# A change to a kernel

A Trainium2 kernel in Tile for eight cores. Each change is traced through the code before it is run; then its result is given, and at the end why.

## The inputs

From the reference program:

~~~python
D_MODEL = 1024
BATCH = 1
SEQ = 256
DEPTH = 2
CTX_LEN = 256
GRID_W = 64
N_MOD = 9
EPS = 1e-6
D_FF = 256 * (-(-(8 * D_MODEL // 3) // 256))
SSD_HEAD_DIM = 64
SSD_HEADS = D_MODEL // SSD_HEAD_DIM
SSD_INNER = SSD_HEADS * SSD_HEAD_DIM
SSD_GROUPS = 2
SSD_STATE = 128
SSD_CONV = 5
SSD_CHUNK = 128
CONV_DIM = SSD_INNER + 2 * SSD_GROUPS * SSD_STATE
POOL_WINDOWS = (2, 4, 8, 16)
N_POOL = len(POOL_WINDOWS)
POOL_WIDTH = D_MODEL
POOL_GROUP = POOL_WIDTH // N_POOL
MIX_A_WIDTH = SSD_INNER + POOL_WIDTH
IN_A = SSD_INNER + CONV_DIM + 2 * SSD_HEADS + POOL_WIDTH
NA_HEAD_DIM = 64
NA_HEADS = D_MODEL // NA_HEAD_DIM
NA_WIDTH = NA_HEADS * NA_HEAD_DIM
WIN_ROWS = 8
WIN_COLS = 16
COL_BLOCK = 16
COL_BAND = COL_BLOCK + WIN_COLS
N_EVEN = (DEPTH + 1) // 2
N_ODD = DEPTH // 2
kernel_name = 'hybrid_ssd_pool_natten_macaron_dit'
_drawn_inputs = setup_float32
def setup_float32(seed: int = 0) -> dict:
    key = jax.random.key(0)
    ks = jax.random.split(key, 26)
    f32 = jnp.float32
    D = D_MODEL
    def nrm(k, shape, scale):
        return jax.random.normal(k, shape, f32) * scale
    dt0 = jnp.exp(jax.random.uniform(ks[14], (N_EVEN, 2, SSD_HEADS), f32, math.log(1e-3), math.log(1e-1)))
    return {
        'x': nrm(ks[0], (BATCH, SEQ, D), 1.0),
        'c': nrm(ks[1], (BATCH, D), 1.0),
        'ctx': nrm(ks[2], (BATCH, CTX_LEN, D), 1.0),
        'c_ctx': nrm(ks[3], (D,), 1.0),
        'ada_w': nrm(ks[4], (DEPTH, D, N_MOD * D), D ** -0.5),
        'ada_b': nrm(ks[5], (DEPTH, N_MOD * D), 0.02),
        'norm_g': 1.0 + nrm(ks[6], (DEPTH, 3, D), 0.1),
        'ffn_w1': nrm(ks[7], (DEPTH, 2, D, D_FF), D ** -0.5),
        'ffn_w3': nrm(ks[8], (DEPTH, 2, D, D_FF), D ** -0.5),
        'ffn_w2': nrm(ks[9], (DEPTH, 2, D_FF, D), D_FF ** -0.5),
        'ssd_in_w': nrm(ks[10], (N_EVEN, D, IN_A), D ** -0.5),
        'ssd_conv_w': nrm(ks[11], (N_EVEN, SSD_CONV, CONV_DIM), SSD_CONV ** -0.5),
        'ssd_conv_b': nrm(ks[12], (N_EVEN, CONV_DIM), 0.02),
        'ssd_dt_bias': dt0 + jnp.log(-jnp.expm1(-dt0)),
        'ssd_a_log': jnp.log(jax.random.uniform(ks[13], (N_EVEN, 2, SSD_HEADS), f32, 1.0, 16.0)),
        'ssd_d': 1.0 + nrm(ks[15], (N_EVEN, SSD_HEADS), 0.1),
        'ssd_norm_g': 1.0 + nrm(ks[16], (N_EVEN, SSD_INNER), 0.1),
        'pool_w': nrm(ks[17], (N_EVEN, N_POOL, POOL_GROUP, POOL_GROUP), POOL_GROUP ** -0.5),
        'pool_scale': 1.0 + nrm(ks[18], (N_EVEN, POOL_WIDTH), 0.1),
        'mix_a_out_w': nrm(ks[19], (N_EVEN, MIX_A_WIDTH, D), MIX_A_WIDTH ** -0.5),
        'na_qkv_w': nrm(ks[20], (N_ODD, D, 3 * NA_WIDTH), D ** -0.5),
        'na_rpb': nrm(ks[21], (N_ODD, NA_HEADS, 2 * WIN_ROWS - 1, 2 * WIN_COLS - 1), 0.2),
        'na_out_w': nrm(ks[22], (N_ODD, NA_WIDTH, D), NA_WIDTH ** -0.5),
        'final_norm_g': 1.0 + nrm(ks[23], (D,), 0.1),
    }
def setup_float32(seed=0):
    import zlib
    import numpy as np
    out = dict(_drawn_inputs(seed))
    spreads = {}
    factors = {'ssd_conv_b': 7.458, 'ssd_d': 8.0, 'na_rpb': 5.56}
    for name, (base, spread) in spreads.items():
        noise = np.random.default_rng([zlib.crc32(name.encode()), seed]).standard_normal(out[name].shape)
        drawn = base * np.exp(spread * noise) if base else spread * noise
        out[name] = __import__('jax').numpy.asarray(drawn.astype(out[name].dtype))
    for name, factor in factors.items():
        out[name] = (out[name] * factor).astype(out[name].dtype)
    return out
def setup_inputs():
    return {k: jnp.asarray(v).astype(jnp.bfloat16) for k, v in setup_float32(0).items()}
~~~

## The kernel

This version passes the check below. Parts that the changes do not touch are left out, as marked.

~~~python
import numpy as np
import ml_dtypes
import concourse.bass as bass
from concourse import mybir
BF = mybir.dt.bfloat16
F32 = mybir.dt.float32
I32 = mybir.dt.int32
OP = mybir.AluOpType
AF = mybir.ActivationFunctionType
AX = mybir.AxisListType
W8 = ("core_a", "core_b", "hbm")
EPS = 1e-6
# ... lines 13 to 28 left out
def _consts():
# ... lines 30 to 43 left out
    cs = np.clip(qc - 8, 0, 48)
    kc = np.arange(64)[None, :]
    m = np.where((kc >= cs[:, None]) & (kc < cs[:, None] + 16), 0.0, NEG)
    parts.append(np.concatenate([m, m], 0))
    return np.concatenate(parts, 1).astype(ml_dtypes.bfloat16)
def _pool_mats():
    t = np.arange(256)
    out = np.zeros((4, 256, 256), np.float32)
    for g, w in enumerate((2, 4, 8, 16)):
# ... lines 53 to 58 left out
def kernel(tc, ins, outs):
    from contextlib import ExitStack
    with ExitStack() as es:
        _body(tc, ins, outs, es)
class _Model:
    XL = 150.0
    def __init__(self):
        self.eng = dict.fromkeys(("PE", "ACT", "DVE", "POOL"), 0.0)
        self.fin = {}
# ... lines 68 to 73 left out
    def pe_cost(self, t, cols, rows, floor):
        k = int((t + 8650.0) // 3413.333)
        def warm(j):
            return self.tick.get(j - 1, 0) >= 3060
        c = cols * (0.833 if not warm(k) else 0.513 if warm(k - 1) else 0.427)
        self.tick[k] = self.tick.get(k, 0) + cols * rows / 128.0
        return max(c, floor)
    def when(self, name, e):
        t = self.fin.get(name, 0.0)
        return t + (0.0 if e == "PE" and self.by.get(name) == "PE" else self.XL)
    def record(self, e, op, out, srcs, extra):
# ... lines 85 to 94 left out
        t = max(t, self.fin.get("slot" + out.name, 0.0))
        psum = any("PSUM" in str(x.space) for x in srcs)
        if e == "PE":
            cols = n
            if any("float32" in str(x.dtype) for x in srcs):
                cols *= 4
            t = max(t, self.read.get(out.name, -self.XL) + self.XL)
# ... lines 102 to 108 stand in the diff
        elif e == "DVE":
            half = not psum and all("float32" not in str(x.dtype) for x in list(srcs) + [out])
            if n <= 16:
                c = 75
            elif op in ("tensor_scalar", "tensor_copy") and not psum:
# ... lines 114 to 122 left out
        self.fin[out.name] = max(self.fin.get(out.name, 0.0), t)
        self.by[out.name] = e
        for x in srcs:
            self.use[x.name] = max(self.use.get(x.name, 0.0), t)
            if e != "PE":
                self.read[x.name] = max(self.read.get(x.name, 0.0), t)
    def exchange(self, dst, src, ns):
        t = max(self.eng["POOL"], self.fin.get(src.name, 0.0)) + 500.0
        t = max(t, self.dma) + ns
        self.dma = t
        self.fin[dst.name] = t + 250.0
        self.by[dst.name] = "DMA"
class _Eng:
    def __init__(self, real, e, model):
        self.__dict__.update(real=real, e=e, model=model)
    def __getattr__(self, op):
# ... lines 139 to 141 left out
        def call(*a, **kw):
            r = f(*a, **kw)
            out = kw.get("out", a[0] if a else None)
            vals = list(a[1:] if "out" not in kw else a) + [v for k, v in kw.items() if k != "out"]
            srcs = [x for x in vals if hasattr(x, "name") and hasattr(x, "space")]
            extra = a[2] if op == "activation" and len(a) > 2 else None
            self.model.record(self.e, op, out, srcs, extra)
# ... lines 149 to 152 left out
class _Sched:
    def __init__(self, model):
        self.m = model
        self.tasks = []
        self.ev = set()
        self.idle = None
    def add(self, gen, prio, *deps):
        self.tasks.append([gen, prio, deps])
    def post(self, name):
        self.ev.add(name)
    def ready(self, deps):
        t = 0.0
        for d in deps:
            if isinstance(d, str):
                if d not in self.ev:
# ... lines 168 to 178 left out
    def run(self):
        while self.tasks:
            now = self.m.eng["PE"]
            best = None
            for k in self.tasks:
                r = self.ready(k[2])
                if r is not None:
                    key = (max(r, now + 40.0), k[1])
                    if best is None or key < best[0]:
                        best = (key, k)
            assert best is not None, "all tasks blocked"
            k = best[1]
            if self.idle is not None and best[0][0] - now > 400.0:
# ... lines 192 to 198 left out
def _body(tc, ins, outs, es):
    nc = tc.nc
    mdl = _Model()
    V, A, T, G = [
        _Eng(x, e, mdl) for x, e in ((nc.vector, "DVE"), (nc.scalar, "ACT"), (nc.tensor, "PE"), (nc.gpsimd, "POOL"))
    ]
    S = nc.sync
# ... lines 206 to 211 left out
    sch = _Sched(mdl)
# ... lines 213 to 215 left out
    hold = set()
# ... lines 217 to 222 left out
    def W(shape, dt, name):
        return wp.tile(shape, dt, name=name, tag=name)
    def B(shape, dt, tag, bufs=1):
        return slot(ap.tile(shape, dt, name=tag, tag=tag, bufs=bufs), tag, bufs)
# ... lines 227 to 233 left out
    sch.banks = free_banks
    def PM(dt=F32):
        f = free_banks()
        assert f, "no bank to write to"
        u, k = min(f)
        t = pmm.tile([128, 512 if dt == F32 else 1024], dt, name="mm", tag=f"mm{k}")
        if banks[k] is not None:
            mdl.fin["slot" + t.name] = u + 150.0
        banks[k] = t.name
        return t
    def PS(dt=F32):
        return slot(psm.tile([128, 512 if dt == F32 else 1024], dt, name="sm", tag="sm"), "sm", 2)
# ... lines 246 to 272 left out
    qkv = inw[:, :, 0:384]
    now = outw[:, 0, :]
    pT = outw[:, 1:3, :].rearrange("p h (k q) -> p h k q", k=4)
# ... lines 276 to 280 left out
    warm = W([128, 2], F32, "warm")
    V.memset(warm[:], 0.0)
    S.dma_start(out=crow[0:1, :], in_=ins["c"][:, :])
    A.dma_start(out=crow[1:2, :], in_=ins["c_ctx"][:].unsqueeze(0))
    S.dma_start(out=xin["c"][:], in_=ins["ctx"][0].rearrange("(c p) d -> p c d", p=128))
    A.dma_start(out=cid[:], in_=cidr[:, :])
    A.activation(warm[:], warm[:], AF.Silu)
    for t_, ns in ((crow, 2500.0), (xin["c"], 2800.0), (cid, 3300.0), (xin["l"], 3200.0), (vec, 6500.0)):
        mdl.fin[t_.name] = ns
# ... lines 290 to 318 left out
        mdl.fin[out.name] = lf[-1]
# ... lines 320 to 332 left out
    S.dma_start(out=xin["l"][:], in_=ins["x"][0].rearrange("(c p) d -> p c d", p=128))
    ada0 = [load_ada(0, 0)]
    A.dma_start(out=vec[18:24, :], in_=ins["norm_g"].rearrange("a b p -> (a b) p"))
    A.dma_start(out=vec[24:25, :], in_=ins["final_norm_g"][:].unsqueeze(0))
    A.dma_start(out=vec[25:26, :], in_=ins["ssd_norm_g"][:, :])
# ... lines 338 to 342 left out
    def load_ffn(i, j, after=()):
        for h in range(2):
            for n, nm in enumerate(("ffn_w1", "ffn_w3")):
                src = ins[nm][i, j].rearrange("(k p) f -> p k f", p=128)
                if after and after[2 * h + n] is not None:
                    gate_on.append(after[2 * h + n])
# ... lines 349 to 353 left out
    def load_w2(i, j, after=None):
        src = ins["ffn_w2"][i, j]
        if after is not None:
            gate_on.append(after)
# ... lines 358 to 364 left out
    def early_loads2():
        dma_t[0] = 14500.0
        load_w2(0, 0, hlast[0])
        g4 = S.snap(pid // 4)
        g2 = S.snap(pid // 2)
# ... lines 370 to 387 left out
        S.dma_start(out=cst[:], in_=cdram[:, :])
# ... lines 389 to 408 left out
        for o, x in smalls:
            S.dma_start(out=o, in_=x)
        smalls.clear()
    ada1 = []
    def late_loads():
        depth[0] = 1
        for j in (0, 3, 6):
            ada1.append(load_ada(1, j))
        load_ffn(1, 0)
        scr = nc.dram_tensor("na_scr", [14, 64 * 127], BF)
        S.dma_start(
# ... lines 420 to 422 left out
        for qr in range(4):
            for h in range(2):
                e0 = 7 * h + 3 - qr
                src = scr[e0 : e0 + 4, 63 : 63 + 64 * 126].rearrange("e (q u) -> q e u", u=126)[:, :, 0:64]
                S.dma_start(out=nab[64 * (qr % 2) : 64 * (qr % 2) + 64, h, qr // 2, :, :], in_=src)
    def na_loads():
        qw = ins["na_qkv_w"][0].rearrange("(k p) f -> p k f", p=128)
        for j in (1, 2, 0):
            wload(qkv[:, :, j * 128 : (j + 1) * 128], qw[:, :, bass.ds(pid * 128 + j * 1024, 128)], 1456)
# ... lines 432 to 436 left out
    ID, ONE = cid[:, 0:128], cid[:, 128:256]
    TRI = (U, L)
    MASK = (MF, MB)
    DEC = (GT, LT)
    xdtp = {s: W([128, 2, 2, 256], BF, f"xdtp_{s}") for s in "cl"}
# ... lines 442 to 448 stand in the diff
    mdb = [W([128, 8, n], F32, f"mdb{k}") for k, n in enumerate((6, 12, 18))]
    fin = [W([128, 8, 128], BF, f"fin{t}") for t in range(2)]
    ssh = [W([128, 8, 1], F32, f"ssh{t}") for t in range(2)]
    ssb0 = W([128, 8, 4], F32, "ssb_0")
    shf = [W([128, 8, 4], BF, "shf0"), W([128, 8, 6], BF, "shf1")]
    shared = [hb[s][:] for s in "cl"] + [rb[s][:] for s in "cl"] + [t[:] for t in ssb] + [t[:] for t in mdb] + [t[:] for t in fin] + [t[:] for t in ssh] + [ssb0[:], shf[0][:], shf[1][:]]
    cc_ = es.enter_context(
        tc.collective(replica_groups=[list(range(8))], shared_outs=shared, sems=52)
    )
    sems = list(cc_.sems)
# ... lines 459 to 461 left out
    def gather(dst, src):
        mdl.exchange(dst, src, 1470.0 * dst.free_size() / 2048 if dst.free_size() >= 1024 else 40.0)
        LOG("ag" if dst.shape[-1] == 256 else "ag_small", mdl.fin[dst.name])
        sem = sems.pop(0)
        n = cc_.remote_dma_broadcast_einops(dst, src, remote_sem=sem, repeat="R p f -> S p R f")
        cc_.wait_inc(sem, n, acquire=[dst])
    def a2a(dst, src):
        mdl.exchange(dst, src, 1470.0 * dst.free_size() / 2048 if dst.free_size() >= 1024 else 140.0)
        LOG("a2a" if dst.shape[-1] == 256 else "a2a_small", mdl.fin[dst.name])
        sem = sems.pop(0)
        n = cc_.remote_dma_broadcast_einops(dst, src, remote_sem=sem, rearrange="R p S f -> S p R f")
        cc_.wait_inc(sem, n, acquire=[dst])
# ... lines 474 to 478 left out
    T.transpose(p[:, 0:2], crow[:], ID[0:2, 0:2])
    A.activation(s2[:], p[:, 0:2], AF.Silu)
    V.tensor_copy(out=identf[:], in_=ID)
# ... lines 482 to 502 left out
    def mod_part(i, at, j0, nj, k, ns, prio):
        ps = PS()
        src = W([128, 8, nj, 2], F32, f"mds{k}")
        for t in range(nj * 8):
            col = (t % 24) * 128
            T.matmul(ps[:, 2 * t : 2 * t + 2], lhsT=at[t // 24][:, col : col + 128], rhs=s2[:], start=True, stop=True)
            if t % 24 == 23 and t + 1 < nj * 8:
                yield prio, at[(t + 1) // 24]
        modsrc[0] = V.tensor_copy(out=src[:], in_=ps[:, 0 : 16 * nj].rearrange("p (j q s) -> p q j s", j=nj, q=8))
# ... lines 512 to 514 left out
        V.tensor_reduce(out=red[:], in_=mdb[k][:].rearrange("p r f -> p f r"), axis=AX.X, op=OP.add)
# ... lines 516 to 521 left out
        if k:
            js = (3, 6) if i == 0 else (0, 3, 6)
            sh = W([128, 2 * len(js)], BF, f"shs{i}")
            for q, j in enumerate(js):
# ... lines 526 to 529 left out
        sch.post(f"mod{i}{ns[0]}")
    X = {}
    def load_x(s):
        p = PS(BF)
        for c in range(2):
            T.transpose(p[:, c * 128 : c * 128 + 128], xin[s][:, c, :], ID)
        X[s] = B([128, 256], F32, f"X{s}", bufs=2)
        V.tensor_copy(out=X[s][:], in_=p[:, 0:256])
    SI = {"l": 0, "c": 1}
    def newton(tot, s, n=2):
        y = B([128, n], F32, "ny0" + s)
        V.tensor_scalar(
            out=y[:].bitcast(I32), in0=tot.bitcast(I32), scalar1=-0.5, scalar2=1597463007.0, op0=OP.mult, op1=OP.add
        )
        for it in range(2):
            a = B([128, n], F32, f"na{it}" + s)
            V.scalar_tensor_tensor(out=a[:], in0=y[:], scalar=-0.5, in1=tot, op0=OP.mult, op1=OP.mult)
            b = B([128, n], F32, f"nb{it}" + s)
            V.tensor_tensor(out=b[:], in0=a[:], in1=y[:], op=OP.mult)
            y2 = B([128, n], F32, f"ny{it + 1}" + s)
            V.scalar_tensor_tensor(out=y2[:], in0=b[:], scalar=1.5, in1=y[:], op0=OP.add, op1=OP.mult)
            y = y2
        return y
# ... lines 553 to 555 left out
    def rstd_bcast(s, src, prio, *need):
        sq = B([128, 256], BF, "sq" + s)
        square(sq[:], src)
        yield 0.0, sq
        p = PS()
        for c in range(2):
            T.matmul(p[:, c : c + 1], lhsT=sq[:, c * 128 : c * 128 + 128], rhs=ONE[:, 0:1], start=True, stop=True)
        ss = B([128, 2], F32, "ss" + s)
        V.tensor_scalar(out=ss[:], in0=p[:, 0:2], scalar1=128 * EPS, scalar2=None, op0=OP.add)
        dst = ssb[ssi[0]]
        ssi[0] += 1
        gather(dst[:], ss[:])
        yield 0.0, dst
        tot = B([128, 2], F32, "tot" + s)
        V.tensor_reduce(out=tot[:], in_=dst[:].rearrange("p r f -> p f r"), axis=AX.X, op=OP.add)
        y = newton(tot[:], s)
        yield (0.0, y) + need
        p2 = PS()
        for c in range(2):
            T.matmul(
                p2[:, c * 128 : c * 128 + 128],
# ... lines 577 to 581 left out
        rbc[s] = p2
    def first_stats():
        ps = PS()
        for q, s in enumerate("cl"):
            sq = B([128, 256], BF, "sq" + s)
            A.activation(sq[:], X[s][:], AF.Square)
            for c in range(2):
                T.matmul(
                    ps[:, 2 * q + c : 2 * q + c + 1],
                    lhsT=sq[:, c * 128 : c * 128 + 128],
# ... lines 592 to 595 left out
        ss = W([128, 4], F32, "ss0")
        i = V.tensor_scalar(out=ss[:], in0=ps[:, 0:4], scalar1=128 * EPS, scalar2=None, op0=OP.add)
        gather(ssb0[:], ss[:])
        return i
    def first_rstd():
        tot = W([128, 4], F32, "tot0")
        V.tensor_reduce(out=tot[:], in_=ssb0[:].rearrange("p r f -> p f r"), axis=AX.X, op=OP.add)
        y = newton(tot[:], "z", n=4)
        for q, s in enumerate("cl"):
            p2 = PS()
            for c in range(2):
                T.matmul(
                    p2[:, c * 128 : c * 128 + 128],
# ... lines 609 to 613 left out
            rbc[s] = p2
    def norm_gather(s, i, n, prio, first=False):
        if not first:
            yield from rstd_bcast(s, X[s][:], prio, "mod01")
        r = rbc[s]
        t = B([128, 256], F32, "t1", bufs=2)
# ... lines 620 to 628 left out
        yield prio, hb[s]
    rsb = {}
    rtok = {}
    def stats(s, sq, ev):
        p = PS()
# ... lines 634 to 640 stand in the diff
        ssi[0] += 1
        gather(dst[:], ss[:])
# ... lines 643 to 649 stand in the diff
            T.matmul(
                p2[:, c * 128 : c * 128 + 128],
                lhsT=y[:, c : c + 1].to_broadcast([128, 128]),
                rhs=identf[:],
# ... lines 654 to 662 stand in the diff
        k = SI[s]
        def send():
            h = B([128, 256], BF, "hloc" + s)
            V.tensor_scalar(out=h[:], in0=X[s][:], scalar1=gs[:, 3 * i + n, k : k + 1], scalar2=None, op0=OP.mult)
            gather(hb[s][:], h[:])
        if need is None:
            send()
        sq = B([128, 256], BF, "sq" + s)
        square(sq[:], X[s][:])
        if warmf is not None:
            A.activation(warm[:], warm[:], warmf)
        sch.add(stats(s, sq, f"r{s}{i}{n}"), 0.0, sq)
        if need is not None:
# ... lines 676 to 679 left out
    def ffn_bias(i, j, prio):
        p = PS()
        c0 = 2 if i == 0 else 4 * j
        for m, M in enumerate((128, 128, 96)):
# ... lines 684 to 696 left out
        V.tensor_copy(out=b[:, 0:4, :].rearrange("p a s -> p (a s)"), in_=p[:, 0:8])
        V.tensor_copy(out=b[0:96, 4:6, :].rearrange("p a s -> p (a s)"), in_=p[0:96, 8:12])
        bT[i, j] = b
        sch.post(f"b{i}{j}")
    def evac(out, in_):
        n = out.free_size()
        t = mdl.when(in_.name, "ACT")
        a = max(mdl.eng["ACT"], t) + 50 + 0.836 * n
        v = max(mdl.eng["DVE"], t) + 64 + 1.04 * n
        if a <= v:
            A.copy(out, in_)
        else:
            V.tensor_copy(out=out, in_=in_)
    def on_act(out, src, extra):
        n = out.free_size()
        psum = "PSUM" in str(src.space)
        t = mdl.when(src.name, "ACT")
        a = max(mdl.eng["ACT"], t) + (50 if psum else 93) + extra + 0.836 * n
        v = max(mdl.eng["DVE"], t) + (64 + 1.06 * n if psum else 131 + 0.52 * n)
        return a <= v
    def shifted(out, src, bias):
        if on_act(out, src, 93):
            A.activation(out, src, AF.Identity, bias=bias)
        else:
            V.tensor_scalar(out=out, in0=src, scalar1=bias, scalar2=None, op0=OP.add)
    def scaled(out, src, scale):
        if on_act(out, src, 93):
            A.activation(out, src, AF.Copy, scale=scale)
        else:
            V.tensor_scalar(out=out, in0=src, scalar1=scale, scalar2=None, op0=OP.mult)
    def square(out, src):
        t = mdl.when(src.name, "ACT")
        if max(mdl.eng["ACT"], t) + 307.0 <= max(mdl.eng["DVE"], t) + 335.0:
            A.activation(out, src, AF.Square)
        else:
            V.tensor_tensor(out=out, in0=src, in1=src, op=OP.mult)
    def reduce_residual(s, i, n, ysrc):
# ... lines 734 to 737 left out
        for q in range(8):
            T.matmul(p[:, 0:256], lhsT=ID, rhs=r[:, q, :], start=(q == 0), stop=(q == 7))
        k = SI[s]
        xn = B([128, 256], F32, f"X{s}", bufs=2)
# ... lines 742 to 750 left out
    def ffn(s, i, j, prio, warmf=None, halves=False):
# ... lines 752 to 766 left out
        def second(m, M, p, sg):
# ... lines 768 to 770 left out
            t3 = B([128, 256], F32, "t3", bufs=2)
# ... lines 772 to 781 left out
        def known():
            ev = (f"b{i}{j}", f"r{s}{i}{n}")
# ... lines 784 to 856 left out
        V.tensor_copy(out=vB[:], in_=p[:, 0:20])
# ... lines 858 to 864 left out
        V.tensor_scalar(out=dcol[0:64, :], in0=hv[0:64, 8:9], scalar1=0.5, scalar2=None, op0=OP.mult)
        V.tensor_scalar(out=dcol[64:128, :], in0=hv[64:128, 9:10], scalar1=0.5, scalar2=None, op0=OP.mult)
        V.tensor_scalar(out=diagD[:], in0=ID, scalar1=dcol[:], scalar2=None, op0=OP.mult)
# ... lines 868 to 881 left out
        V.tensor_copy(out=mixb[:].rearrange("p u s -> p (u s)"), in_=p[:, 0:8])
        V.tensor_scalar(out=zb05[:], in0=mixb[:, 0, :], scalar1=0.5, scalar2=None, op0=OP.mult)
# ... lines 884 to 904 left out
        G.tensor_scalar(out=y0[:], in0=ex[:], scalar1=1.0, scalar2=None, op0=OP.add)
        G.tensor_tensor(out=num[:], in0=y0[:], in1=ey[:], op=OP.subtract)
        G.tensor_tensor(out=den[:], in0=y0[:], in1=ey[:], op=OP.add)
        yield 0.0, den
        V.reciprocal(ey[:], den[:])
        V.scalar_tensor_tensor(out=num[:], in0=num[:], scalar=2.0, in1=ey[:], op0=OP.mult, op1=OP.mult)
        V.tensor_tensor(out=y1[:], in0=num[:], in1=y1[:], op=OP.add)
        V.scalar_tensor_tensor(out=dt[:], in0=raw[:], scalar=0.0, in1=y1[:], op0=OP.max, op1=OP.add)
        ndA = B([128, 2, 4], BF, "ndA" + s)
        V.tensor_tensor(out=ndA[:], in0=dt[:], in1=acoef[:].unsqueeze(1).to_broadcast([128, 2, 4]), op=OP.mult)
        dA = B([128, 2, 4], BF, "dA" + s)
        V.tensor_scalar(out=dA[:], in0=ndA[:], scalar1=-1.0, scalar2=None, op0=OP.mult)
        V.tensor_scalar(out=dt[:], in0=dt[:], scalar1=0.5, scalar2=None, op0=OP.mult)
# ... lines 918 to 926 left out
        V.scalar_tensor_tensor(out=wdt[:], in0=dec[:, :, 0:4], scalar=0.5, in1=dt[:], op0=OP.mult, op1=OP.mult)
# ... lines 928 to 967 left out
    def side(s, box, prio):
# ... lines 969 to 975 left out
        V.tensor_tensor(out=tz[:], in0=pz[:, 0:256], in1=r[:], op=OP.mult)
# ... lines 977 to 983 left out
        zs = B([128, 256], F32, "zs" + s)
        V.scalar_tensor_tensor(out=zs[:], in0=zt[:], scalar=1.0, in1=zv[:], op0=OP.add, op1=OP.mult)
# ... lines 986 to 1028 left out
        V.scalar_tensor_tensor(out=o[:], in0=th[:], scalar=1.0, in1=v[:], op0=OP.add, op1=OP.mult)
        xc[m] = o
        sch.post(f"xc{m}{s}")
    def mixer(s, prio):
# ... lines 1033 to 1036 left out
        for m in range(3):
# ... lines 1038 to 1067 left out
            if pj[0][0] == 0:
                raw = B([128, 2, 4], F32, "dtraw" + s)
# ... lines 1070 to 1187 left out
        cs = {}
# ... lines 1189 to 1206 left out
        zs = box["zs"]
        yz = B([128, 256], F32, "yz" + s)
        yield prio, gg[1], cs[1][0], xdtp[s], hpd[s, 0], hpd[s, 1]
        py = pyy.tile([128, 512], F32, name="py", tag="st")
        T.matmul(py[:, 0:256], lhsT=diagD[:], rhs=xc[0][:], start=True, stop=False)
        for c in range(2):
            cols = slice(c * 128, c * 128 + 128)
            for hd in range(4):
                d, hh = hd // 2, hd % 2
                T.matmul(py[:, cols], lhsT=xdtp[s][:, c, d, hh * 128 : hh * 128 + 128], rhs=gg[c][:, hd, :], start=False, stop=False)
        for c in range(2):
            cols = slice(c * 128, c * 128 + 128)
            cst_, lo, hi = cs[c]
            for hd in range(lo, hi):
                d, hh = hd // 2, hd % 2
                T.matmul(
                    py[:, cols],
                    lhsT=hpd[s, c][:, d, hh * 128 : hh * 128 + 128],
# ... lines 1225 to 1228 left out
        V.scalar_tensor_tensor(out=yz[:], in0=py[:, 0:256], scalar=0.5, in1=zs[:], op0=OP.mult, op1=OP.mult)
        yield 0.0, yz, "mx" + s
        yield from rstd_bcast(s, yz[:], prio, box["mx"])
# ... lines 1232 to 1234 left out
        V.scalar_tensor_tensor(out=yn[:], in0=yz[:], scalar=vT[:, 25:26], in1=r[:, 0:256], op0=OP.mult, op1=OP.mult)
# ... lines 1236 to 1247 left out
        ps = [PM(), PM(), PM()]
        for e in range(3):
            omm(ps[e], e, 0, 0)
            omm(ps[e], e, 0, 1)
        yield prio, yn
        for e in range(3):
            omm(ps[e], e, 0, 2)
            evac(y[:, e, :], ps[e][:, 0:256])
        for d in ((3, 4), (5, 6), (7,)):
            p = PM()
            for e, q in enumerate(d):
                for m in range(3):
                    omm(p, q, e, m)
            evac(y[:, d[0] : d[0] + len(d), :].rearrange("p a b -> p (a b)"), p[:, 0 : 256 * len(d)])
            yield (prio,)
        yield from reduce_residual(s, 0, 1, y)
    kT = {}
    bqk = W([128, 2, 2], F32, "bqk")
    vb = {s: W([128, 128], F32, f"vb_{s}") for s in "cl"}
# ... lines 1267 to 1273 left out
    def kv_bias(prio):
        p = PS()
        for u in range(2):
            for k in range(8):
                T.matmul(
                    p[:, 2 * u : 2 * u + 2],
                    lhsT=qkv[:, k, u * 128 : u * 128 + 128],
# ... lines 1281 to 1284 left out
        V.tensor_copy(out=bqk[:].rearrange("p u s -> p (u s)"), in_=p[:, 0:4])
        yield (prio,)
        p = PS()
        for q, s in enumerate("lc"):
            for k in range(8):
                T.matmul(
                    p[:, q * 128 : q * 128 + 128],
                    lhsT=shf[1][:, k, 2 + q : 3 + q].to_broadcast([128, 128]),
                    rhs=qkv[:, k, 256:384],
# ... lines 1294 to 1296 left out
            V.tensor_copy(out=vb[s][:], in_=p[:, q * 128 : q * 128 + 128])
        nabias()
        sch.post("bkv")
    def kv(s, prio):
        h = hb[s]
        pk = PM()
# ... lines 1303 to 1313 stand in the diff
                T.matmul(
                    pv[:, c * 128 : c * 128 + 128],
                    lhsT=h[:, k, c * 128 : c * 128 + 128],
                    rhs=qkv[:, k, 256:384],
# ... lines 1318 to 1321 left out
        yield 0.0, rsb[s]
        r = rsb[s]
        e = SI[s]
        tk = B([128, 256], F32, "t1", bufs=2)
# ... lines 1326 to 1344 stand in the diff
                V.scalar_tensor_tensor(
                    out=vpad[:, k0 + c, hh, hh * 64 : hh * 64 + 64],
                    in0=pv[:, c * 128 + hh * 64 : c * 128 + hh * 64 + 64],
                    scalar=rtok[s][:, c : c + 1],
                    in1=vb[s][:, hh * 64 : hh * 64 + 64],
# ... lines 1350 to 1356 stand in the diff
    hbh = {}
    rsh = {}
    for t in range(2):
        rbh[t] = rb[HG[t]][:, 0:4, :].rearrange("p a (b c) -> p (a b) c", c=128)
        hbh[t] = hb[HG[t]][:, 0:4, :].rearrange("p a (b c) -> p (a b) c", c=128)
    def down_half(i, j, t, hid, prio):
        y = B([128, 8, 128], BF, "ysrc" + HG[t])
        for d in range(0, 8, 4):
            p = PM()
            for e in range(4):
                for m, M in enumerate((128, 128, 96)):
# ... lines 1368 to 1373 left out
                    )
                if e == 1:
                    yield (prio,)
            evac(y[:, d : d + 4, :].rearrange("p a b -> p (a b)"), p[:])
# ... lines 1378 to 1386 stand in the diff
        xn = B([128, 128], F32, "X" + HG[t], bufs=2)
        V.scalar_tensor_tensor(
            out=xn[:],
            in0=p[:, 0:128],
            scalar=gate[:, 3 * i + n, 0:1],
            in1=Xh[t],
            op0=OP.mult,
# ... lines 1394 to 1411 stand in the diff
        return sq
    def send_sum(t, sq):
# ... lines 1414 to 1441 stand in the diff
    def scale_up(t, pp, hid):
        g = HG[t]
        b = bT[1, 1]
        tok = slice(t * 128, t * 128 + 128)
        yield 0.0, f"u{t}1"
        yield 0.0, rsb["l"], pp[0]
        r = rsb["l"]
# ... lines 1449 to 1451 left out
        def part(m):
            M = Ms[m]
            c0 = 256 * (m % 2)
            ts[m] = B([128, 2, 128], F32, ("t3", "t1", "t3")[m], bufs=2)
            V.tensor_tensor(
                out=ts[m][0:M],
                in0=pp[m // 2][0:M, c0 : c0 + 256].rearrange("p (u q) -> p u q", u=2),
                in1=r[0:M, tok].unsqueeze(1).to_broadcast([M, 2, 128]),
                op=OP.mult,
            )
            sg[m] = B([128, 128], BF, "sg", bufs=2)
            A.activation(sg[m][0:M, :], ts[m][0:M, 0, :], AF.Silu, bias=b[0:M, 2 * m, 0:1])
        def join(m):
# ... lines 1465 to 1474 left out
            hid.append(hd)
        part(0)
        part(1)
        join(0)
        yield 0.0, f"u{t}2"
        yield 0.0, pp[1]
# ... lines 1481 to 1486 stand in the diff
        tok = slice(t * 128, t * 128 + 128)
# ... lines 1488 to 1498 stand in the diff
                    p[:, u * 128 : u * 128 + 128],
                    lhsT=qkv[:, k, u * 128 : u * 128 + 128],
                    rhs=h[:, k, :],
                    start=(k == 0),
                    stop=(k == 7),
                )
# ... lines 1505 to 1542 stand in the diff
            pr = B([128, 512], BF, f"edec{hh}" + g)
# ... lines 1544 to 1575 stand in the diff
                T.matmul(
                    po[:, 0:128],
                    lhsT=vpad[:, k, hh, :],
                    rhs=pT[:, hh, k, tok],
                    start=(hh == 0 and k == 0),
                    stop=(hh == 1 and k == 3),
                )
        oT = W([128, 128], BF, f"oT{t}")
        evac(oT[:], po[:, 0:128])
        yield prio, oT
        y = B([128, 8, 128], BF, "ysrc" + g)
        for d in range(0, 8, 4):
            p = PM()
# ... lines 1589 to 1591 left out
                    lhsT=now[:, (d + e) * 128 : (d + e) * 128 + 128],
                    rhs=oT[:],
                    start=True,
                    stop=True,
                )
# ... lines 1597 to 1603 stand in the diff
        pp = []
        sch.add(scale_up(t, pp, hid), 0.0, "b11", "r2")
        for m, M in enumerate((128, 128, 96)):
            if m != 1:
                pp.append(PM())
            p = pp[-1]
            c0 = 256 * (m % 2)
            for u in range(2):
                for k in range(8):
                    T.matmul(
                        p[0:M, c0 + u * 128 : c0 + u * 128 + 128],
                        lhsT=w13[1, 1][:, u, k, m * 128 : m * 128 + M],
                        rhs=h[:, k, :],
                        start=(k == 0),
# ... lines 1618 to 1640 stand in the diff
        yield 0.0, fin[t]
# ... lines 1642 to 1652 stand in the diff
            return
        p = PM()
        spare.add(p.name)
        while mdl.eng["PE"] < until:
            T.matmul(p[:, 0:128], lhsT=ID, rhs=ONE, start=True, stop=True)
    def stream_c():
        yield from g["c"]
        yield from ffn("c", 0, 0, 1)
        yield from scale_gather("c", 0, 1, 3, None, "mod01")
        yield 1.0, "prep"
        yield from mixer("c", 3)
        yield from scale_gather("c", 0, 2, 5)
        yield from ffn("c", 0, 1, 5)
        yield 1.0, "mod10"
        yield from scale_gather("c", 1, 0, 7)
        yield from ffn("c", 1, 0, 7)
        yield from scale_gather("c", 1, 1, 9)
        yield from kv("c", 9)
        sch.post("kvc")
    def stream_l():
        yield from g["l"]
        yield from ffn("l", 0, 0, 2, AF.Exp)
        late_loads()
        sch.post("late")
        yield from scale_gather("l", 0, 1, 4, None, "mod01")
        yield from mixer("l", 4)
        na_loads()
        sch.post("naw")
        yield from scale_gather("l", 0, 2, 6)
        yield from ffn("l", 0, 1, 6)
        yield 1.0, "mod10"
        yield from scale_gather("l", 1, 0, 8)
        yield from ffn("l", 1, 0, 8, None, True)
    def mods0():
        yield from mod_part(0, [ada0[1][0], ada0[2][0]], 3, 6, 1, (1, 2), 0.7)
        yield 2.9, inw, shf[0]
        yield from mix_bias(2.9)
        yield 4.4, w2[0, 1], shf[0]
        yield from ffn_bias(0, 1, 4.4)
    def mods1():
        yield 4.5, "late"
        yield 4.5, ada1[0][0]
        yield from mod_part(1, [a[0] for a in ada1], 0, 9, 2, (0, 1, 2), 4.5)
        yield 5.5, w2[1, 0], shf[1]
        yield from ffn_bias(1, 0, 5.5)
        yield 8.5, "naw"
        yield 8.5, inw
        yield from kv_bias(8.5)
        yield 11.5, w2[1, 1]
        yield from ffn_bias(1, 1, 11.5)
    def prep_():
        yield from prep()
        sch.post("prep")
    with tc.manual_schedule():
# ... lines 1707 to 1713 stand in the diff
        V.tensor_copy(out=vT[:], in_=p[:, 0:26])
        V.tensor_scalar(out=vT[:, 18:26], in0=vT[:, 18:26], scalar1=32.0, scalar2=None, op0=OP.mult)
        mp = mod_part(0, [ada0[0][0]], 0, 3, 0, (0,), 0.0)
        next(mp)
        early_loads((None, i1, modsrc[0], None))
# ... lines 1719 to 1726 left out
        sch.add(mods0(), 1.5, ada0[1][0])
        sch.add(prep_(), 0.5, est["prep"])
        sch.add(mods1(), 4.5)
        sch.add(stream_c(), 1.0, hb["c"])
        sch.add(stream_l(), 2.0, hb["l"])
        for t in range(2):
            sch.add(tail(t, 10.0 + t), 10.0 + t, f"y{t}10")
        sch.idle = keep_clock
        sch.run()
~~~

## The check

Each version is built for the chip and then run in the instruction-level simulator with its race detector on. The run must end, and the outputs must be finite and agree with the reference within bounds. A version can fail by a data race, a semaphore race, a deadlock, NaN or inf, wrong values, a read of memory that it has not written, or a refusal by the build. The simulator fills memory that was never written with NaN and refuses most reads of bytes that still belong to an earlier tile. Tile gives a tile its slot at its first write; tiles of one tag take their slots in the order in which the code first writes them, while other ready work may be reordered; a deadlock over slots is found when the kernel is built. The race detector takes semaphore waits and drains, with what follows from them, as order. Queue order serves between TensorE's matmuls and transposes, except in the row-tile case below; on another engine it does not order a compute instruction's write after an earlier compute instruction's read, whatever the distance. It also counts as data races, when nothing orders them, two engines on one PSUM bank and 32-partition quadrant, reads included; two matmuls from different row tiles of one tiling mode into one bank and quadrant; and two Pool instructions in which different Q7 cores both read or both write the same 16 partitions, the cores being counted from each operand's start partition. A wait on an engine's compute instruction covers its earlier compute instructions. Most reads of SBUF or PSUM bytes last written under another tensor's name are refused, padding included.

## Change 1, to the kernel above

~~~diff
--- before.py
+++ after.py
@@ -102,7 +102,7 @@
             c = self.pe_cost(t, cols, srcs[0].shape[0], 27.0 if out.shape[0] == 128 else 80.0)
         elif e == "ACT":
             c = (50 if psum else 93) + 0.836 * n + (93 if len(srcs) > 1 else 0)
-            f = {"Exp": "e", "Tanh": "e", "Silu": "s", "Softplus": "l"}.get(str(extra).split(".")[-1])
+            f = {"Exp": "e", "Tanh": "e", "Silu": "s", "Sqrt": "q"}.get(str(extra).split(".")[-1])
             if f and f != self.table and not (f == "e" and str(extra).endswith("Tanh") and self.table == "s"):
                 self.table = f
                 c += 1283
@@ -442,7 +442,7 @@
     hpd = {(s, c): W([128, 2, 256], BF, f"hpd_{s}{c}") for s in "cl" for c in range(2)}
     xpad = {(s, m): W([128, 260], BF, f"xpad_{s}{m}") for s in "cl" for m in range(3)}
     vpad = W([128, 4, 2, 128], BF, "vpad")
-    qpad = W([128, 2, 256], BF, "qpad")
+    qT = W([128, 256], BF, "qT")
     hb = {s: W([128, 8, 256], BF, f"hb_{s}") for s in "cl"}
     rb = {s: W([128, 8, 256], BF, f"rb_{s}") for s in "cl"}
     ssb = [W([128, 8, 2], F32, f"ssb{n}") for n in range(13)]
@@ -634,7 +634,14 @@
         for c in range(2):
             T.matmul(p[:, c : c + 1], lhsT=sq[:, c * 128 : c * 128 + 128], rhs=ONE[:, 0:1], start=True, stop=True)
         yield from stats_tail(s, p, ev)
-    def stats_tail(s, p, ev):
+    def root(tot, s, nextf):
+        q = B([128, 2], F32, "ny0" + s)
+        A.activation(q[:], tot, AF.Sqrt)
+        y = B([128, 2], F32, "ny2" + s)
+        V.reciprocal(y[:], q[:])
+        A.activation(warm[:], warm[:], nextf)
+        return y
+    def stats_tail(s, p, ev, nextf=None, keep=False):
         ss = B([128, 2], F32, "ss" + s)
         V.tensor_scalar(out=ss[:], in0=p[:, 0:2], scalar1=128 * EPS, scalar2=None, op0=OP.add)
         dst = ssb[ssi[0]]
@@ -643,7 +650,7 @@
         yield 0.0, dst
         tot = B([128, 2], F32, "tot" + s)
         V.tensor_reduce(out=tot[:], in_=dst[:].rearrange("p r f -> p f r"), axis=AX.X, op=OP.add)
-        y = newton(tot[:], s)
+        y = newton(tot[:], s) if nextf is None else root(tot[:], s, nextf)
         yield 0.0, y
         p2 = PS()
         for c in range(2):
@@ -654,9 +661,12 @@
                 start=True,
                 stop=True,
             )
-        r = B([128, 256], F32, "rsb" + s)
-        A.copy(r[:], p2[:, 0:256])
-        rsb[s] = r
+        if keep:
+            rsb[s] = p2
+        else:
+            r = B([128, 256], F32, "rsb" + s)
+            A.copy(r[:], p2[:, 0:256])
+            rsb[s] = r
         rtok[s] = y
         sch.post(ev)
     def scale_gather(s, i, n, prio, warmf=None, need=None):
@@ -1303,11 +1313,6 @@
         for k in range(8):
             T.matmul(pk[:, 0:256], lhsT=qkv[:, k, 128:256], rhs=h[:, k, :], start=(k == 0), stop=(k == 7))
         yield (prio,)
-        if s == "l":
-            pq = PM()
-            for k in range(8):
-                T.matmul(pq[:, 0:256], lhsT=qkv[:, k, 0:128], rhs=h[:, k, :], start=(k == 0), stop=(k == 7))
-            yield (prio,)
         pv = PM()
         for c in range(2):
             for k in range(8):
@@ -1326,19 +1331,6 @@
         V.tensor_tensor(out=tk[:], in0=pk[:, 0:256], in1=r[:], op=OP.mult)
         kT[s] = W([128, 256], BF, f"kT_{s}")
         A.activation(kT[s][:], tk[:], AF.Identity, bias=bqk[:, 1, e : e + 1])
-        if s == "l":
-            tq = B([128, 256], F32, "t3", bufs=2)
-            V.tensor_tensor(out=tq[:], in0=pq[:, 0:256], in1=r[:], op=OP.mult)
-            for hh in range(2):
-                r0 = hh * 64
-                V.tensor_scalar(
-                    out=qpad[r0 : r0 + 64, hh, :],
-                    in0=tq[r0 : r0 + 64, :],
-                    scalar1=bqk[r0 : r0 + 64, 0, 0:1],
-                    scalar2=0.125,
-                    op0=OP.add,
-                    op1=OP.mult,
-                )
         k0 = 0 if s == "l" else 2
         for c in range(2):
             for hh in range(2):
@@ -1350,7 +1342,7 @@
                     op0=OP.mult,
                     op1=OP.add,
                 )
-        yield (prio,) + ((qpad, kT[s]) if s == "l" else ())
+        yield (prio,)
     HG = "lc"
     Xh = {}
     rbh = {}
@@ -1378,9 +1370,9 @@
             yield (prio,)
         a2a(rbh[t], y[:])
         sch.post(f"y{t}{i}{j}")
-    def residual_half(t, i, n):
+    def residual_half(t, i, n, prio=0.0):
         r = rbh[t]
-        yield 0.0, r
+        yield prio, r
         p = PS()
         for q in range(8):
             T.matmul(p[:, 0:128], lhsT=ID, rhs=r[:, q, :], start=(q == 0), stop=(q == 7))
@@ -1394,18 +1386,6 @@
             op1=OP.add,
         )
         Xh[t] = xn[:]
-    def newton1(tot, s):
-        y = B([128, 1], F32, "ny0" + s)
-        V.tensor_scalar(
-            out=y[:].bitcast(I32), in0=tot.bitcast(I32), scalar1=-0.5, scalar2=1597463007.0, op0=OP.mult, op1=OP.add
-        )
-        for it, c in enumerate((-3.0, -12.0)):
-            u = B([128, 1], F32, f"na{it}" + s)
-            V.scalar_tensor_tensor(out=u[:], in0=y[:], scalar=tot, in1=y[:], op0=OP.mult, op1=OP.mult)
-            z = B([128, 1], F32, f"ny{it + 1}" + s)
-            V.scalar_tensor_tensor(out=z[:], in0=u[:], scalar=c, in1=y[:], op0=OP.add, op1=OP.mult)
-            y = z
-        return y
     def sumsq_half(t):
         sq = B([128, 128], BF, "sq" + HG[t])
         square(sq[:], Xh[t])
@@ -1414,28 +1394,32 @@
         p = PS()
         T.matmul(p[:, 0:1], lhsT=sq[:], rhs=ONE[:, 0:1], start=True, stop=True)
         ss = B([128, 1], F32, "ss" + HG[t])
-        A.activation(ss[:], p[:, 0:1], AF.Copy, scale=256.0, bias=256 * 128 * EPS)
+        A.activation(ss[:], p[:, 0:1], AF.Copy, scale=1.0, bias=128 * EPS)
         dst = ssh.pop(0)
         gather(dst[:], ss[:])
         return dst
     def rstd_half(t, dst):
         tot = B([128, 1], F32, "tot" + HG[t])
         V.tensor_reduce(out=tot[:], in_=dst[:].rearrange("p r f -> p f r"), axis=AX.X, op=OP.add)
-        return newton1(tot[:], HG[t])
+        q = B([128, 1], F32, "root" + HG[t])
+        A.activation(q[:], tot[:], AF.Sqrt)
+        y = B([128, 1], F32, "rroot" + HG[t])
+        V.reciprocal(y[:], q[:])
+        return y
     sqh = {}
     sent = []
     def stats_both(n):
         p = PS()
         for t in range(2):
             T.matmul(p[:, t : t + 1], lhsT=sqh[t][:], rhs=ONE[:, 0:1], start=True, stop=True)
-        yield from stats_tail("l", p, f"r{n}")
-    def send_half(t, n, warmf=None):
+        yield from stats_tail("l", p, f"r{n}", AF.Exp if n == 1 else AF.Silu, n == 1)
+    def send_half(t, n):
         h = B([128, 128], BF, "hloc" + HG[t])
         V.tensor_scalar(out=h[:], in0=Xh[t], scalar1=gs[:, 3 + n, 0:1], scalar2=None, op0=OP.mult)
         gather(hbh[t], h[:])
-        if warmf is not None:
-            A.activation(warm[:], warm[:], warmf)
         sqh[t] = sumsq_half(t)
+        if t == 0:
+            A.activation(warm[:], warm[:], AF.Sqrt)
         sent.append(n)
         if sent.count(n) == 2:
             sch.add(stats_both(n), 0.0, sqh[0], sqh[1])
@@ -1481,6 +1465,8 @@
         part(2)
         join(1)
         join(2)
+        if t:
+            A.activation(warm[:], warm[:], AF.Sqrt)
         sch.post(f"h{t}")
     def tail(t, prio):
         g = HG[t]
@@ -1488,11 +1474,10 @@
         yield prio, f"y{t}10"
         Xh[t] = X["l"][:, tok]
         yield from residual_half(t, 1, 0)
-        send_half(t, 1, None if t else AF.Exp)
+        send_half(t, 1)
         h = hbh[t]
         yield prio, h
         p = PM()
-        hold.add(p.name)
         for u in range(2):
             for k in range(8):
                 T.matmul(
@@ -1505,38 +1490,43 @@
             yield (prio,)
         for k in range(8):
             T.matmul(p[:, 256:384], lhsT=h[:, k, :], rhs=qkv[:, k, 256:384], start=(k == 0), stop=(k == 7))
+        raw = B([128, 256], F32, "yz" + g)
+        evac(raw[:], p[:, 0:256])
+        vv = B([128, 2, 128], F32, "zs" + g)
+        evac(vv[:, 0, :], p[:, 256:384])
         yield 0.0, "bkv", "r1"
         yield 0.0, rsb["l"]
         r, y = rsb["l"], rtok["l"]
         kq = B([128, 2, 128], F32, "t1", bufs=2)
         V.tensor_tensor(
             out=kq[:],
-            in0=p[:, 0:256].rearrange("p (u q) -> p u q", u=2),
+            in0=raw[:].rearrange("p (u q) -> p u q", u=2),
             in1=r[:, tok].unsqueeze(1).to_broadcast([128, 2, 128]),
             op=OP.mult,
         )
         if t == 0:
             kT["l"] = W([128, 256], BF, "kT_l")
         A.activation(kT["l"][:, tok], kq[:, 1, :], AF.Identity, bias=bqk[:, 1, 0:1])
-        for hh in range(2):
-            r0 = hh * 64
-            V.tensor_scalar(
-                out=qpad[r0 : r0 + 64, hh, tok],
-                in0=kq[r0 : r0 + 64, 0, :],
-                scalar1=bqk[r0 : r0 + 64, 0, 0:1],
-                scalar2=0.125,
-                op0=OP.add,
-                op1=OP.mult,
-            )
+        V.tensor_scalar(
+            out=qT[:, tok], in0=kq[:, 0, :], scalar1=bqk[:, 0, 0:1], scalar2=0.125, op0=OP.add, op1=OP.mult
+        )
+        G.tensor_scalar(out=vv[:, 1, :], in0=vv[:, 0, :], scalar1=y[:, t : t + 1], scalar2=None, op0=OP.mult)
+        G.tensor_tensor(
+            out=vpad[:, t].rearrange("p h e -> p (h e)").rearrange("p (a b) -> p a b", b=64)[:, 0:4:3, :],
+            in0=vv[:, 1, :].rearrange("p (h e) -> p h e", h=2),
+            in1=vb["l"][:].rearrange("p (h e) -> p h e", h=2),
+            op=OP.add,
+        )
         sch.post(f"kv{t}")
         yield prio, "kv0", "kv1"
-        yield prio, kT["l"], qpad
+        yield prio, kT["l"], qT
         sc = []
         for hh in range(2):
             ps = PS() if hh else PM()
-            lq = qpad[:, hh, tok]
-            T.matmul(ps[:, 256:512], lhsT=lq, rhs=kT["c"][:], start=True, stop=True)
-            T.matmul(ps[:, 0:256], lhsT=lq, rhs=kT["l"][:], start=True, stop=False)
+            ch = slice(hh * 64, hh * 64 + 64)
+            lq = qT[ch, tok]
+            T.matmul(ps[:, 256:512], lhsT=lq, rhs=kT["c"][ch, :], start=True, stop=True)
+            T.matmul(ps[:, 0:256], lhsT=lq, rhs=kT["l"][ch, :], start=True, stop=False)
             T.matmul(ps[:, 0:256], lhsT=ID, rhs=nab[:, hh, t].rearrange("p r c -> p (r c)"), start=False, stop=True)
             nm = B([128, 1], F32, f"nmax{hh}{t}")
             V.tensor_reduce(out=nm[:], in_=ps[:], axis=AX.X, op=OP.max, negate=True)
@@ -1544,32 +1534,20 @@
             sm = B([128, 1], F32, f"psum{hh}{t}")
             A.activation(pr[:], ps[:], AF.Exp, bias=nm[:], accum_out=sm[:])
             sc.append((pr, sm))
-        for hh in range(2):
-            V.scalar_tensor_tensor(
-                out=vpad[:, t, hh, hh * 64 : hh * 64 + 64],
-                in0=p[:, 256 + hh * 64 : 320 + hh * 64],
-                scalar=y[:, t : t + 1],
-                in1=vb["l"][:, hh * 64 : hh * 64 + 64],
-                op0=OP.mult,
-                op1=OP.add,
-            )
-        hold.discard(p.name)
-        sch.post(f"v{t}")
-        yield 0.0, sc[0][0]
-        pn = []
         for hh, (pr, sm) in enumerate(sc):
-            rc = B([128, 1], F32, f"rcp{hh}{t}")
-            V.reciprocal(rc[:], sm[:])
-            q = B([128, 512], BF, f"gdec{hh}" + g)
-            V.tensor_scalar(out=q[:], in0=pr[:], scalar1=rc[:], scalar2=None, op0=OP.mult)
-            pn.append(q)
-        for hh in range(2):
-            yield prio, pn[hh]
-            pt = PM(BF)
+            yield 0.0, pr
+            dg = B([128, 128], BF, f"cs{hh}" + g)
+            G.tensor_scalar(out=dg[:], in0=ID, scalar1=sm[:], scalar2=None, op0=OP.divide)
+            sc[hh] = (pr, dg)
+        for hh, (pr, dg) in enumerate(sc):
+            yield prio, dg
+            pt = PM()
             for k in range(4):
-                T.transpose(pt[:, k * 128 : k * 128 + 128], pn[hh][:, k * 128 : k * 128 + 128], ID)
-            evac(pT[:, hh, :, tok], pt[:, 0:512].rearrange("p (k q) -> p k q", k=4))
-        yield prio, pT, "v0", "v1"
+                T.matmul(
+                    pt[:, k * 128 : k * 128 + 128], lhsT=pr[:, k * 128 : k * 128 + 128], rhs=dg[:], start=True, stop=True
+                )
+            evac(pT[:, hh, :, tok], pt[:].rearrange("p (k q) -> p k q", k=4))
+        yield prio, pT, vpad
         po = PM()
         for hh in range(2):
             for k in range(4):
@@ -1597,7 +1575,7 @@
             evac(y[:, d : d + 4, :].rearrange("p a b -> p (a b)"), p[:])
         a2a(rbh[t], y[:])
         yield from residual_half(t, 1, 1)
-        send_half(t, 2, AF.Silu if t else None)
+        send_half(t, 2)
         h = hbh[t]
         yield prio, h
         hid = []
@@ -1618,23 +1596,24 @@
                         stop=(k == 7),
                     )
                 if u == 0:
-                    yield (prio,)
+                    yield (9.0 + t / 2,)
             if m:
                 sch.post(f"u{t}{m}")
-            yield (prio,)
+            yield (9.0 + t / 2,)
         yield prio, f"h{t}"
         yield prio, hid[2]
         yield from down_half(1, 1, t, [q[:] for q in hid], prio)
-        yield from residual_half(t, 1, 2)
+        yield from residual_half(t, 1, 2, 12.0 - t)
         sq = sumsq_half(t)
         xg = B([128, 128], BF, "xg" + g)
         V.tensor_scalar(out=xg[:], in0=Xh[t], scalar1=vT[:, 24:25], scalar2=None, op0=OP.mult)
+        yield 0.0, sq
+        dst = send_sum(t, sq)
+        yield 0.0, xg
         p = PS(BF)
         T.transpose(p[:, 0:128], xg[:], ID)
         fs = W([128, 128], BF, f"fs{t}")
         evac(fs[:], p[:, 0:128])
-        yield 0.0, sq
-        dst = send_sum(t, sq)
         gather(fin[t][:], fs[:])
         yield 0.0, dst
         yr = rstd_half(t, dst)
@@ -1642,11 +1621,10 @@
         oo = B([128, 8, 128], BF, f"ysrc{g}")
         for e in range(2):
             q = slice(4 * e, 4 * e + 4)
-            if e:
-                A.activation(oo[:, q], fin[t][:, q], AF.Copy, scale=yr[:])
-            else:
-                V.tensor_scalar(out=oo[:, q], in0=fin[t][:, q], scalar1=yr[:], scalar2=None, op0=OP.mult)
-        (S if t else A).dma_start(out=outs[0][0, tok, :].rearrange("p (r d) -> p r d", r=8), in_=oo[:])
+            V.tensor_scalar(out=oo[:, q], in0=fin[t][:, q], scalar1=yr[:], scalar2=None, op0=OP.mult)
+            (A if e else S).dma_start(
+                out=outs[0][0, tok, 512 * e : 512 * e + 512].rearrange("p (r d) -> p r d", r=4), in_=oo[:, q]
+            )
     def keep_clock(until):
         f = free_banks()
         if len(f) < 2 or min(f)[0] + 200.0 > mdl.eng["PE"]:
@@ -1707,7 +1685,7 @@
         load_x("c")
         load_x("l")
         i1 = first_stats()
-        for t in list(xpad.values()) + list(xdtp.values()) + list(hpd.values()) + [vpad, qpad]:
+        for t in list(xpad.values()) + list(xdtp.values()) + list(hpd.values()) + [vpad]:
             G.memset(t[:], 0.0)
         p = PM(BF)
         T.transpose(p[:, 0:26], vec[0:26, :], ID[0:26, 0:26])
~~~

### Trace

1. Hunks in order.
- Model: the "Softplus" table key becomes "Sqrt". It changes the modelled clocks, which steer the traced order and the engine that `evac` picks.
- `qpad` [128,2,256] is replaced by `qT` [128,256] BF.
- New `root` (tags `ny0`, `ny2`, tile `warm`); `stats_tail` gains `nextf` and `keep`; with `keep`, `rsb[s]` is the PSUM tile `p2` (tag `sm`, 2 slots).
- `kv` loses its `s == "l"` branch and `pq`.
- `residual_half` gains `prio`; `newton1` goes.
- `send_sum` scale 256 becomes 1; `rstd_half` uses Sqrt and reciprocal (tags `root`, `rroot`).
- `send_half` and `scale_up` warm the Sqrt table.
- `tail`: `hold` goes; `raw` (tag `yz`) and `vv` (tag `zs`) evacuate `p`; the value path moves to Pool; scores use 64-row operands; normalisation becomes a matmul with a diagonal `dg` (tag `cs`).
- Priorities change; `send_sum` is called before the transpose; the output is stored as two DMAs.
- The `qpad` memset goes.

2. `qT` without a memset: is any unwritten byte read? The write `out=qT[:, tok]` covers all 128 partitions for 128 columns, and the read `lq = qT[ch, tok]` takes rows 0–63 or 64–127 of the same columns. Tail 0 writes 0:128 and tail 1 writes 128:256, each before its own read. `qpad` needed zeros because it contracted over 128 rows; 64-row contraction needs none. `kT["c"][ch, :]` starts on the same partition as `lq`, as the tile position demands.

3. Do the 64-row matmuls conflict in a bank? For hh=0, `ps = PM()`: row tile 0 writes 256:512, then 0:256, then the K=128 `ID` matmul adds onto 0:256. For hh=1, `PS()` gives another pool's bank with row tile 64. So no bank receives both 64-row tiles within one tail, and both tails assign hh the same way. The `ID` matmul is a full-array tile, a different tiling mode from the 64-row one, so the rule about row tiles of one mode does not apply.
Bits: the second `start=True` clears the whole bank's bits, but 256:512 is already complete and is not accumulated further. The `ID` matmul finds bits set on 0:256 and adds. The sums are right.

4. `keep` for n=1: what reads `p2`? `in1=r[:, tok].unsqueeze(1)` on VectorE, with `in0=raw[:]` now in SBUF. One tensor input is from PSUM, which is legal; had `p` stayed as `in0`, there would be two. For n=2, `keep` is False, so `scale_up` still multiplies PSUM `pp` by an SBUF `rsb`.

5. Can holding `p2` in one of two `sm` slots block? It stays until both tails have written `kq`. Between, tail 0 stops at `yield prio, "kv0", "kv1"` before its own `PS()`, so neither tail takes a slot early. Other users of `PS` would be `kv_bias` (two tiles) and `ffn_bias(1, 1)` (one). The tail waits on "bkv" as well as "r1"; were `kv_bias` still untraced when `p2` is made, its two tiles would have to take the other slot in turn while the reader waits for "bkv". `kv_bias` runs at priority 8.5, waits last for "naw" and `inw`, and the scheduler picks by readiness; the c stream's `kv("c")` uses `bqk` and `vb`, and `tail` uses `kT["c"]` directly. The lines that gate `kv("c")` and the l halves are left out. One `ffn_bias` tile fits the other slot. No printed line shows a cycle; this remains a schedule-dependent worry.

6. `hold` removed: could `p` be given away before its last read? Its readers are now `evac(raw[:], p[:, 0:256])` and `evac(vv[:, 0, :], p[:, 256:384])`, consecutive with no yield between. The late read of `p[:, 256 + hh * 64 ...]`, which needed the hold, is gone. The posts "v0" and "v1" go together with their one wait, replaced by `vpad`.

7. Value path. `vv[:, 1]` = `vv[:, 0]` × `y[:, t:t+1]`; `vpad[:, t]` flattened to 256 columns is split a=4, b=64; `0:4:3` gives a=0 (columns 0–63, head 0) and a=3 (192–255, head 1, offset 64). These match the old `hh * 64` targets at k=t. All operands are in SBUF, which Pool can access. Every operand starts at partition 0, so each Q7 core reads and writes its own 16 partitions, and the second instruction reads what its own core wrote. The memset of `vpad` remains, and both tails write `vpad` before posting "kv{t}", so `po` sees both.

8. Normalisation. `dg` = `ID` / `sm`, on Pool: diagonal 1/sum, zeros elsewhere, `sm` being at least about 1 since `nm` is the negated row maximum. The Trainium skill does not say whether Pool takes a divide in this form; no printed line refuses it. The matmul gives out[key, q] = pr[q, key]/sum[q], the former transposed normalised block. `pt` is F32 [128,512], 2 KiB, one bank; four `start=True` groups on disjoint columns, none accumulating later. `pT[:, hh, :, tok]` is [128,4,128], matching the rearranged `pt`. `pr` and `dg` are both BF.

9. Scaling. `newton1` with factors −3 and −12 returned 16/sqrt(tot), tot being 256 times the sum: 1/sqrt(sum). Now scale 1 and bias 128·EPS, then Sqrt and reciprocal: the same 1/sqrt(sum). `root` likewise equals `newton`. `warm` starts at 0 and passes through Silu, Exp and Sqrt: 0, 1, then e, sqrt(e) and so on, never negative and never large, so no NaN.

10. Tags. `ny2l` from n=1 is read by both tails' Pool scaling; the next writer, `root` for n=2, is added only after both `send_half(t, 2)`. `rstd_half` has its own `root` and `rroot`. `yz`, `zs` and `cs` come from the mixers, which end before the tails: `yzc` and `zsc` for tail 1 belong to the c stream. `raw` is 256 F32 and `vv` is 2×128 F32, the former sizes.

11. Collectives. Every core traces the same program, so the reordered `gather` calls pop the same semaphores, and the count is unchanged. Remote overwrite of `hbh[t]` for n=2 follows the all-to-all from every core, each sent after that core's projections read the old `hbh[t]`; in `tail`, `raw` and `vv` feed that send. `rbh[t]` is protected the same way by the gather of `h`.

12. Output. Half e stores `oo[:, 4e:4e+4]`, [128,4,128], to columns 512e to 512e+511, also viewed as r=4, d=128. Together they cover all 1024 columns.

13. Weighing. No certain fault was found. The riskiest new access is `kq` reading `p2` in PSUM, closed by `raw` being in SBUF and by `yield prio, "kv0", "kv1"` before any tail takes another `sm` slot. Remaining risks are a slot cycle through left-out scheduling lines, and the Pool divide. The forecast is a pass.

Verdict before the run: it passes the check (chance of passing: 80 in 100).

### Result

The version was refused by the build.

~~~text
AssertionError: tensor_scalar on nc.gpsimd: op0=divide and op1=bypass must each be one of bypass, add, subtract, mult, max, min, is_equal, is_gt, is_ge, is_le, is_lt, the Pool engine's TENSOR_SCALAR op set (neuron-cc: NCC_IXCG966 "Instruction engine check failed (Pool)"; a bit-vector op pair is a Vector-engine-only form there, NCC_IBIR766). not_equal and the bit-vector ops run on nc.vector.tensor_scalar; divide, pow, mod and abs_max on neither engine's tensor_scalar
~~~

## Trying a fix

The message says that a tensor_scalar on nc.gpsimd carries op0=divide with op1=bypass, and that the Pool set holds bypass, add, subtract, mult, max, min and comparisons, but no divide. The only printed line with that pair is the new `G.tensor_scalar(out=dg[:], in0=ID, scalar1=sm[:], scalar2=None, op0=OP.divide)`. Steps 8 and 13 listed it as a risk and let it stand. Moving the line to VectorE would not help, since the message names neither engine's tensor_scalar for divide. A repair has to supply 1/`sm` per partition first and then multiply, as the removed `rc` code did. `V.reciprocal` gives it, and Pool can still build the diagonal with mult. The other printed Pool tensor_scalar lines, including the one that writes `vv[:, 1, :]`, use only add or mult.

~~~diff
--- before.py
+++ after.py
@@ -1538,5 +1538,7 @@
             yield 0.0, pr
             dg = B([128, 128], BF, f"cs{hh}" + g)
-            G.tensor_scalar(out=dg[:], in0=ID, scalar1=sm[:], scalar2=None, op0=OP.divide)
+            rc = B([128, 1], F32, f"rcp{hh}{t}")
+            V.reciprocal(rc[:], sm[:])
+            G.tensor_scalar(out=dg[:], in0=ID, scalar1=rc[:], scalar2=None, op0=OP.mult)
             sc[hh] = (pr, dg)
         for hh, (pr, dg) in enumerate(sc):
~~~

Mult with bypass is in the listed Pool set, and `dg` again holds 1/`sm` on its diagonal and zeros elsewhere. The four `rcp` tags are one fp32 column each and were there before the change, so space should hold. All operands are in SBUF and start at partition 0. The build stopped before the rest was tried, so the 64-row score matmuls beside the full-array `ID` matmul and the kept `p2` slot may still hide a fault. Chance of passing: 73 in 100.

The patched version passed the check.

The run confirms that the build accepts the reciprocal and the Pool multiply, and that the rest of the change passes with them, the 64-row score matmuls and the kept `p2` included; the patched version was not run on a chip. The patch cures the fault. It gives up the single-instruction `dg`: VectorE now runs first and Pool waits for `rc`. The multiply could also stand on VectorE, beside the reciprocal.

## Why change 1 failed

The rule is the Pool op set for `tensor_scalar`, and it comes from the message. It is tested when the call is traced, so the build stops there and no program comes out. The kernel before the change never met it, because it normalised on VectorE with `V.reciprocal(rc[:], sm[:])` and an `op0=OP.mult` on `pr`.

The trace in hindsight. Step 8 quoted the divide on Pool and closed on "no printed line refuses it". That closes a step on the absence of a rule. The removed lines showed `V.reciprocal` followed by a multiply, and `V.reciprocal(ey[:], den[:])` shows the same habit elsewhere; the other printed Pool arithmetic uses only add, subtract and mult. An op new to the kernel deserved the top rank, yet step 13 left it last among the remaining risks.

Step 9's account of `warm` agrees with the printed calls, if the `AF.Exp` handed to `ffn` in `stream_l` (its body is left out) takes the 0 to 1: the Sqrt in `send_half` for n=1 leaves 1, the Exp that `root` runs for n=1 gives e, and the Sqrt in `send_half` for n=2 gives sqrt(e). The value stays non-negative and finite, as the step says.

The slot worry of step 5 did not occur in the patched version, which keeps those lines. The step's list of other `PS` users was short, though: `stats` and `stats_tail` each take one for the c stream, whose `scale_gather("c", 1, 1)` starts them, and the printed lines do not show that these are done before the kept `p2` is made.

To carry over. When a change moves arithmetic to Pool or brings in an ALU op that the kernel has not used on that engine, check the op against that instruction's op set; `divide` is accepted by neither engine's `tensor_scalar`, so use a reciprocal and a multiply.
